# A change to a kernel

A Trainium2 kernel in raw Bass. Each change is traced through the code before it is run; then its result is given, and at the end why.

## The inputs

From the reference program:

~~~python
D_MODEL = 1024
BATCH = 1
SEQ = 1024
DEPTH = 1
N_MIXERS = 4
EPS = 1e-6
LN_EPS = 1e-5
CHUNK = 128
D_FF = 4 * D_MODEL
GM_WIDTH = 2 * D_MODEL
GM_GROUPS = 8
GM_GDIM = GM_WIDTH // GM_GROUPS
S5_WIDTH = D_MODEL
S5_GROUP = 16
S5_GROUPS = S5_WIDTH // S5_GROUP
S5_STATE = 64
S5_DT_MIN = 1e-3
S5_DT_MAX = 1e-1
RET_HEADS = max(4, D_MODEL // 256)
RET_DK = D_MODEL // RET_HEADS
RET_DV = 2 * RET_DK
RET_QD = RET_HEADS * RET_DK
RET_VD = RET_HEADS * RET_DV
ROPE_BASE = 10000.0
SC_WIDTH = D_MODEL
CONV_WIDTH = 3
kernel_name = "interleaved_hybrid_gmlp_s5_retnet_shortconv"
~~~

The reference program's inputs, by name, type and shape:

~~~text
x: float32 [1, 1024, 1024]
norm1_g: float32 [1, 1024]
norm2_g: float32 [1, 1024]
mlp_w1: float32 [1, 1024, 4096]
mlp_w2: float32 [1, 4096, 1024]
final_g: float32 [1024]
a_w_in: float32 [1, 1024, 4096]
a_ln_g: float32 [1, 2048]
a_ws: float32 [1, 8, 128, 128]
a_bs: float32 [1, 8, 128]
a_w_out: float32 [1, 2048, 1024]
b_w_in: float32 [0, 1024, 1024]
b_log_dt: float32 [0, 64]
b_a_re: float32 [0, 64, 64]
b_a_im: float32 [0, 64, 64]
b_b_re: float32 [0, 64, 64, 16]
b_b_im: float32 [0, 64, 64, 16]
b_c_re: float32 [0, 64, 16, 64]
b_c_im: float32 [0, 64, 16, 64]
b_d: float32 [0, 1024]
b_w_glu: float32 [0, 1024, 2048]
c_w_in: float32 [0, 1024, 6144]
c_gn_g: float32 [0, 2048]
c_w_out: float32 [0, 2048, 1024]
d_w_in: float32 [0, 1024, 3072]
d_conv_w: float32 [0, 3, 1, 1024]
d_w_out: float32 [0, 1024, 1024]
~~~

## The kernel

This version passes the check below. Parts that the changes do not touch are left out, as marked.

~~~python
from contextlib import ExitStack
import concourse.bass as bass
from concourse import mybir
F32 = mybir.dt.float32
F32R = mybir.dt.float32r
ALU = mybir.AluOpType
ACT = mybir.ActivationFunctionType
P = 128
T = 1024
D = 1024
W = 2 * D
F = 4 * D
GROUPS = 8
NB = 512
# ... lines 15 to 18 left out
QT = NB // P
# ... lines 20 to 28 left out
STEPPED = {0: [], 4: ["a11", "a12", "s2", "a22"]}
REGIONS = ["a11", "a12", "a22", "s2", "s3", "s4", "s1"]
# ... lines 31 to 41 left out
def unit_double(d, pos, k):
    return (112 if d == 0 else 280 + 56 * (d - 1)) + 8 * pos + k
# ... lines 44 to 65 left out
def trunk(nc, x, norm1_g, norm2_g, mlp_w1, mlp_w2, final_g, a_w_in, a_ln_g, a_ws, a_bs, a_w_out, out):
# ... lines 67 to 73 left out
    with ExitStack() as ctx:
        def at(name, shape, offset, dt=F32):
            return nc.alloc_sbuf_tensor_at(name, shape, dt, offset=offset)
        def sem(name):
            return ctx.enter_context(nc.semaphore(name))
        BASE = 4224
        REGION = 16384
        HALF = 8192
# ... lines 82 to 85 left out
        small_at = v0_at + HALF
        def region(name):
            return BASE + REGION * REGIONS.index(name)
        high = {s: at(f"{s}_high", [P, QT, NB], region(s), F32R) for s in REGIONS}
        low = {s: at(f"{s}_low", [P, QT, NB], region(s) + HALF, F32R) for s in REGIONS}
        raw_a11 = at("raw_a11", [P, QT, NB], region("s3"))
        raw_a21 = at("raw_a21", [P, QT, NB], region("s3") + HALF)
        raw_s3 = at("raw_s3", [P, QT, NB], region("s3") + HALF)
        raw_a12 = at("raw_a12", [P, QT, NB], region("s4"))
        raw_s2 = at("raw_s2", [P, QT, NB], region("s4") + HALF)
        raw_s4 = at("raw_s4", [P, QT, NB], region("s4") + HALF)
        raw_s1 = at("raw_s1", [P, QT, NB], region("s1") + HALF)
        raw_a22 = at("raw_a22", [P, QT, NB], region("a22") + HALF)
        raw_of = {"a12": raw_a12, "s2": raw_s2, "s1": raw_s1, "s3": raw_s3, "s4": raw_s4, "a22": raw_a22}
# ... lines 100 to 106 stand in the diff
        def view(offset, blocks):
            first = (offset - BASE) // 2048
            return memory[:, first:first + blocks, :]
        quarter = [view(q_at + HALF * i, QT) for i in range(4)]
        pair_b11 = view(region("s2"), 2 * QT)
        pair_b12 = view(region("s3"), 2 * QT)
        pair_b22 = view(region("s4"), 2 * QT)
        pair_t2 = view(region("s1"), 2 * QT)
        left3 = view(region("a22"), QT)
        rows = at("rows", [P, MT, D], r_at)
        block_of = {"c11": rows[:, 0:4, 0:NB], "c12": rows[:, 0:4, NB:], "c21": rows[:, 4:8, 0:NB],
                    "c22": rows[:, 4:8, NB:]}
        ring_high = [at(f"ring_high{e}", [P, NB], ring_at + 4096 * e, F32R) for e in range(4)]
        ring_low = [at(f"ring_low{e}", [P, NB], ring_at + 4096 * e + 2048, F32R) for e in range(4)]
# ... lines 121 to 126 left out
        gain_rows = at("gain_rows", [JT, P], v0_at + 4096 + 4 * P)
        ws_t = at("ws_t", [P, GROUPS, P], small_at)
        final_b = at("final_b", [P, D], small_at)
        bias = at("bias", [P, GROUPS, P], small_at + 4096)
        scratch = at("scratch", [P, 2, NB], small_at + HALF)
        tiny_at = [small_at + HALF + 4096]
        def tiny(name, shape):
            size = 4
            for s in shape[1:]:
                size *= s
            t = at(name, shape, tiny_at[0])
            tiny_at[0] += (size + 31) // 32 * 32
            return t
# ... lines 140 to 145 stand in the diff
        neg_g1 = tiny("neg_g1", [P, KT])
        x_sq = tiny("x_sq", [P, 2, MT])
        x_ms = tiny("x_ms", [P, MT])
        x_rms = tiny("x_rms", [P, MT])
        x_rstd = tiny("x_rstd", [P, MT])
        ln_stats = tiny("ln_stats", [P, MT, 4, 6])
        ln_mv = tiny("ln_mv", [P, MT, 2])
        ln_ve = tiny("ln_ve", [P, MT])
        ln_std = tiny("ln_std", [P, MT])
        ln_rstd = tiny("ln_rstd", [P, MT])
        ln_shift = tiny("ln_shift", [P, MT])
        y_sq = tiny("y_sq", [P, 2, MT])
        y_ms_a = tiny("y_ms_a", [P, MT])
# ... lines 159 to 193 left out
        x_landed = {b: sem(f"x_landed_{b}") for b in ("a11_left", "a11_right", "a12", "a21", "a22")}
# ... lines 195 to 204 left out
        final_landed = sem("final_landed")
        g2_landed = sem("g2_landed")
# ... lines 207 to 213 stand in the diff
        out_stored = sem("out_stored")
        last_stored = sem("last_stored")
# ... lines 216 to 219 left out
        low_done = sem("low_done")
        combo_high = sem("combo_high")
        combo_low = sem("combo_low")
        combo_sum = sem("combo_sum")
# ... lines 224 to 268 left out
        def left_index(d, half):
            b = left_buffer(d, half)
            if b == 2:
                return (region("a22") - BASE) // 2048
            return (q_at - BASE) // 2048 + 4 * ((0 if d == 0 else 2) + b)
        def right_index(pos):
            place = {0: "s2", 1: "s2", 2: "s1", 3: "s4", 4: "s3", 5: "s2", 6: "s1"}[pos]
            return (region(place) - BASE) // 2048
# ... lines 277 to 280 left out
        def pair_of(d, pos, k):
            i = left_index(d, 2 * pos + k // 4) + k % 4
            j = right_index(pos) + k
# ... lines 284 to 289 stand in the diff
            eng.wait_ge(drained[bank], fill[what, bank] + 1)
        def y_final(eng, blk):
            for bank in set_of(slot_double(0, Y_FINAL[blk])):
                emptied(eng, ("double", 0, Y_FINAL[blk]), bank)
        def combo_count(n, s, k=3):
            if n == 0:
                return 4 if s == "a11" else 4 + COMBOS.index(s) + 1
            before = ["a11"] + COMBOS
# ... lines 298 to 304 stand in the diff
        @block.tensor
        def _(pe):
# ... lines 307 to 321 left out
            def single_unit(n, pos, k):
# ... lines 323 to 330 left out
                pe.wait_ge(low_done, unit(n, pos, k) + 1)
# ... lines 332 to 345 left out
            def double_unit(d, pos, k):
                pe.wait_ge(low_done, unit_double(d, pos, k) + 1)
                e = (k + 2) % 4
                left, right = (0, 1) if left_first(d, pos, k) else (1, 0)
# ... lines 350 to 357 left out
            def last_units():
                for m in range(4):
                    bank = set_of(slot_double(2, 6))[m]
                    c = slice(m * P, (m + 1) * P)
                    for k in range(4, 8):
                        if m == 0:
                            pe.wait_ge(low_done, unit_double(2, 6, k) + 1)
                        e = pair_entry(2, 6, k)
                        left, right = (0, 1) if left_first(2, 6, k) else (1, 0)
# ... lines 367 to 461 left out
        def _(sp):
            counts = {}
            def load(key, dst, src, signal, name):
                counts[name] = counts.get(name, 0) + 16
                landed[key] = (signal, counts[name])
                sp.dma_start(dst, src).then_inc(signal, 16)
# ... lines 468 to 476 left out
            def load_left(d, half):
# ... lines 478 to 481 left out
                dst = left3 if b == 2 else quarter[(0 if d == 0 else 2) + b]
# ... lines 483 to 486 left out
            def left_freed(d, half):
                if half >= 3:
                    old = half - 3
                    sp.wait_ge(low_done, unit_double(d, old // 2, 4 * (old % 2) + 3) + 1)
                elif d == 2:
                    old = half + 11
                    sp.wait_ge(low_done, unit_double(1, old // 2, 4 * (old % 2) + 3) + 1)
# ... lines 494 to 496 left out
                else:
                    n = 3 if d == 0 else 7
                    sp.wait_ge(low_done, unit(n, 4 + half, 3) + 1)
            def store_sum(n, s, src):
                sp.dma_start(sums_of(n, s), src).then_inc(sum_stored[s], 16)
# ... lines 502 to 509 left out
            def store_block(n, blk):
                block_ready(n, blk)
                if kind(n) == "v":
                    sp.dma_start(v_of(n, blk), block_of[blk]).then_inc(v_stored[blk], 16)
                else:
                    store_sum(n, {"c11": "a11", "c22": "a22", "c12": "a12"}[blk], block_of[blk])
            def store_s(n, i):
                s, src = [("s3", spare[:, :, :]), ("s1", block_of["c21"]), ("s2", block_of["c22"]),
# ... lines 518 to 533 left out
            def single(n):
# ... lines 535 to 541 left out
                if kind(n) == "u":
                    if prev in SUMMED:
                        sp.wait_ge(sum_stored["s3"], 16 * (SUMMED.index(prev) + 1))
# ... lines 545 to 547 left out
                if kind(n) == "u":
                    if prev in SUMMED:
                        sp.wait_ge(sum_stored["s1"], stored("s1", prev))
# ... lines 551 to 554 left out
                sp.wait_ge(low_done, unit(n, 3, 3) + 1)
# ... lines 556 to 575 left out
                if n not in (3, 7):
                    sp.wait_ge(low_done, unit(n, 4, 3) + 1)
# ... lines 578 to 580 left out
                    sp.wait_ge(low_done, unit(n, 5, 3) + 1)
# ... lines 582 to 592 left out
                if n not in (3, 7):
                    sp.wait_ge(low_done, unit(n, 6, 3) + 1)
# ... lines 595 to 604 left out
            def load_rows(d, blk):
                load(("rows", d, blk), block_of[blk],
                     {"c11": x_v[:, 0:4, 0:NB], "c12": x_v[:, 0:4, NB:], "c21": x_v[:, 4:8, 0:NB],
                      "c22": x_v[:, 4:8, NB:]}[blk] if d == 0 else y_of(blk), rows_landed[blk], f"rows_{blk}")
            def load_quads(b, blk, dst):
# ... lines 610 to 622 stand in the diff
                    load_left(d, half)
                if d < 2:
# ... lines 625 to 627 left out
                    left(2)
                    if d == 0:
                        left(4)
                    store_s(n, 0)
                    sp.wait_ge(sum_stored["a11"], last)
                    if d == 1:
                        sp.wait_ge(y_stored["c11"], 16)
                    load_rows(d, "c11")
# ... lines 636 to 639 left out
                    if d == 0:
# ... lines 641 to 644 left out
                        sp.wait_ge(low_done, unit_double(0, 1, 7) + 1)
# ... lines 646 to 670 left out
                if d > 0:
                    sp.wait_ge(low_done, unit_double(d, 1, 7) + 1)
# ... lines 673 to 676 left out
                if d == 0:
                    sp.wait_ge(t_summed, t_sum(3, 3))
                    load_weight(4, "b11")
                    sp.wait_ge(low_done, unit(3, 6, 3) + 1)
# ... lines 681 to 684 left out
                if d == 1:
                    sp.wait_ge(low_done, unit_double(1, 3, 7) + 1)
# ... lines 687 to 690 left out
                if d == 1:
                    sp.wait_ge(low_done, unit_double(1, 4, 7) + 1)
                    load_pair(2, "b12")
                if d == 0:
                    y_final(sp, "c12")
                    sp.dma_start(y_of("c12"), block_of["c12"]).then_inc(y_stored["c12"], 16)
                left(11)
                if d == 0:
                    load_quads("a11", "c12", quad_a11)
                left(12)
                if d == 1:
                    sp.wait_ge(low_done, unit_double(1, 5, 7) + 1)
# ... lines 703 to 705 left out
                left(13)
# ... lines 707 to 709 left out
                if d == 0:
                    y_final(sp, "c22")
# ... lines 712 to 724 stand in the diff
            load_x("a11_left", 0, 0, NB // 2)
            sp.dma_start(quarter[0][:, 0:1, :], weight(0, "b11")[:, 0:1, :]).then_inc(first_landed, 16)
            load_x("a11_right", 0, NB // 2, NB // 2)
            load(("b11", 0), quarter[0][:, 1:4, :], weight(0, "b11")[:, 1:4, :], quarter_landed[0], "quarter0")
            load_x("a12", 0, NB, NB)
            load_weight(0, "b12")
            load_x("a21", 4, 0, NB)
            load_x("a22", 4, NB, NB)
# ... lines 733 to 739 left out
            sp.dma_start(g2_fours[:, :, :], norm2_g.rearrange("a (h p j) -> p (a h) j", h=2, j=4)).then_inc(g2_landed, 16)
# ... lines 741 to 756 left out
        def _(act):
# ... lines 758 to 765 left out
            def split_high(n, pos, k):
# ... lines 767 to 773 left out
                if n == 4 and pos == 0 and k < 2:
                    act.wait_ge(unit_begun, done(unit_double(0, 6, 6)))
# ... lines 776 to 784 left out
            def split_pair_high(d, pos, k):
# ... lines 786 to 790 left out
                else:
                    act.wait_ge(*landed["left", d, 2 * pos + h])
# ... lines 793 to 804 left out
                elif (d, pos, k) == (2, 6, 7):
                    act.wait_ge(low_done, unit_double(2, 4, 7) + 1)
# ... lines 807 to 818 left out
            def evict_turned(blk, banks, steps=range(4)):
                dst = {"a11": raw_a11, "a12": raw_a12, "a21": raw_a21, "a22": raw_a22}[blk]
                kb = int(blk[2]) - 1
                for k in steps:
                    f = 4 * kb + k
                    filled(act, ("turn", 0, blk), banks[k])
                    if blk == "a11":
                        act.wait_ge(combo_low, k + 1)
                    nc.scalar.activation(dst[:, k, :], ps[:, banks[k], :], ACT.Copy, scale=g1[:, f:f + 1])\
                      .then_inc(drained[banks[k]], 1)
            def first_high(k):
# ... lines 830 to 866 stand in the diff
            def snap(n, i):
                pos, blk = [(0, "c11"), (2, "c12"), (3, "c22")][i]
# ... lines 869 to 872 left out
                elif n == 4:
                    act.wait_ge(y_stored[blk], 16)
                elif n > 2:
                    act.wait_ge(s_summed, s_sum(n - 1, 0))
                    act.wait_ge(sum_stored[["a11", "s4", "s2"][i]], stored(["a11", "s4", "s2"][i], n - 1))
# ... lines 878 to 889 left out
            def activate(n, blk):
                banks = chain_set(n)
                if blk == "c21":
# ... lines 893 to 897 left out
                    elif n > 4:
                        act.wait_ge(sum_stored["s1"], stored("s1", n - 1))
                if kind(n) == "v":
                    act.wait_ge(x_inverted, 1)
                    for m in range(4):
                        src = finished(n, blk, m)
# ... lines 904 to 916 left out
                for m in range(4):
                    src = finished(n, blk, m)
                    nc.scalar.activation(block_of[blk][:, m, :], src, ACT.Relu)\
                      .then_inc(drained[banks[m]] if blk == "c21" else relued, 1)
                for m in range(4):
# ... lines 922 to 925 left out
                    nc.scalar.activation(block_of[blk][:, m, :], block_of[blk][:, m, :], ACT.Square).then_inc(acted, 1)
            def normalise(n, blk):
# ... lines 928 to 931 left out
                for m in range(4):
                    c = slice(4 * tb + m, 4 * tb + m + 1)
                    nc.scalar.activation(held[:, m, :], held[:, m, :], ACT.Identity, bias=ln_shift[:, c],
                                         scale=ln_rstd[:, c]).then_inc(normed, 1)
            def square_rows(d, blk, sums, signal, steps=range(4)):
                tb, fb = int(blk[1]) - 1, int(blk[2]) - 1
                pos = Y_FINAL[blk]
                if blk == "c12":
                    act.wait_ge(sum_stored["s3"], 32 if d == 0 else 16 * len(SUMMED))
# ... lines 941 to 944 left out
            def single(n):
                if n == 0:
                    evict_turned("a12", set_of(1))
                    high_combo(0, "a12")
# ... lines 949 to 951 left out
                    evict_turned("a22", set_of(1))
# ... lines 953 to 955 left out
                    snap(0, 0)
# ... lines 957 to 962 stand in the diff
                    split_high(4, 1, 3)
                else:
# ... lines 965 to 968 left out
                    else:
                        activate(n - 1, "c21")
# ... lines 971 to 980 stand in the diff
                    snap(n, 0)
# ... lines 982 to 987 left out
                if n in (0, 4):
                    high_combo(n, "s1")
                split_high(n, 3, 1)
                if n == 0:
                    high_combo(0, "s3")
# ... lines 993 to 1044 left out
            def double(d):
                for pos in range(7):
# ... lines 1047 to 1053 left out
                    if pos == 6 and d == 2:
                        square_rows(2, "c11", o_sq, o_squared, (0, 1))
                    split_pair_high(d, pos, 5)
                    if pos == 6 and d == 2:
                        square_rows(2, "c11", o_sq, o_squared, (2, 3))
                        act.wait_ge(o_step, 2)
                        nc.scalar.activation(o_rms[:, 0:4], o_ms[:, :], ACT.Sqrt).then_inc(o_rooted, 1)
# ... lines 1061 to 1074 stand in the diff
                    for k in range(4):
                        if pos < 6 or d == 1:
                            split_pair_high(d, pos + 1, k)
                        elif d == 0:
# ... lines 1079 to 1081 left out
            def square_x(steps, first, end):
                for m in steps:
                    if (m, first) in ((0, NB), (4, 0)):
                        act.wait_ge(x_landed["a12" if m == 0 else "a21"], 16)
                    if m == 4:
                        act.wait_ge(x_landed["a22"], 16)
# ... lines 1088 to 1123 left out
            for i, m in enumerate((4, 5, 6, 7)):
                square_rows(2, "c21", o_sq, o_squared, [i])
                act.wait_ge(o_squared, 9 + m)
                nc.scalar.activation(o_rms[:, m:m + 1], o_sq[:, 0, m:m + 1], ACT.Sqrt, bias=o_ms_a[:, m:m + 1],
                                     scale=1.0 / D).then_inc(o_rooted, 1)
# ... lines 1129 to 1132 left out
        def _(dve):
# ... lines 1134 to 1154 left out
                    nc.vector.tensor_tensor(block_of["c21"][:, m, :], ps[:, bank, :], scale_b[:, 1, :], ALU.mult)\
# ... lines 1156 to 1158 left out
            def split_low(n, pos, k):
                if pos == 7:
                    n, pos = n + 1, 0
                dve.wait_ge(high_done, unit(n, pos, k) + 1)
                nc.vector.tensor_tensor(ring_low[k][:, :], right_place(n, pos)[:, k, :],
                                        ring_high[k][:, :].bitcast(F32), ALU.subtract).then_inc(low_done, 1)
            def split_pair_low(d, pos, k):
# ... lines 1166 to 1168 left out
                dve.wait_ge(high_done, unit_double(d, pos, k) + 1)
                nc.vector.tensor_tensor(pair_low[e][:, :, :], pair_of(d, pos, k), pair_high[e][:, :, :].bitcast(F32),
                                        ALU.subtract).then_inc(low_done, 1)
# ... lines 1172 to 1176 left out
            def sum_t(n, i):
                q = {b: quarter[i][:, :, :] for b, i in places(n).items()}
                if i == 0:
                    dve.wait_ge(*landed["b12", n])
                    dve.wait_ge(low_done, unit(n, 0, 3) + 1)
                    args = q["b11"], q["b12"], q["b11"]
                elif i == 1:
                    dve.wait_ge(*landed["b22", n])
                    dve.wait_ge(t_summed, t_sum(n, 0))
                    dve.wait_ge(low_done, unit(n, 1, 3) + 1)
# ... lines 1187 to 1190 left out
                else:
                    dve.wait_ge(*landed["b21 again", n])
                    dve.wait_ge(low_done, unit(n, 2, 3) + 1)
                    args = q["b21"], q["b11"], q["b21"]
                nc.vector.tensor_tensor(*args, ALU.subtract).then_inc(t_summed, 1)
            def sum_t_double(d, i, h):
                c = slice(4 * h, 4 * h + 4)
                if i == 0:
                    dve.wait_ge(*landed["b11", d, h])
                    dve.wait_ge(*landed["b12", d, h])
                    dve.wait_ge(low_done, unit_double(d, 0, 4 * h + 3) + 1)
# ... lines 1202 to 1209 left out
                else:
                    dve.wait_ge(*landed["b21", d, h])
                    dve.wait_ge(low_done, unit_double(d, 2, 4 * h + 3) + 1)
                    args = pair_t2[:, c], pair_b11[:, c], pair_t2[:, c]
                nc.vector.tensor_tensor(*args, ALU.subtract).then_inc(t_summed, 1)
            def first_low(k):
                dve.wait_ge(combo_high, k + 1)
                nc.vector.scalar_tensor_tensor(out=low["a11"][:, k, :], in0=ps[:, 4 + k, :], scalar=g1[:, k:k + 1],
                                               in1=high["a11"][:, k, :].bitcast(F32), op0=ALU.mult, op1=ALU.subtract)\
                  .then_inc(combo_low, 1)
            def low_a11(n, k):
                dve.wait_ge(combo_high, (10 if n == 4 else 0) + k + 1)
                nc.vector.tensor_tensor(low["a11"][:, k, :], raw_a11[:, k, :], high["a11"][:, k, :].bitcast(F32),
                                        ALU.subtract).then_inc(combo_low, 1)
            def low_turned(s):
                for k in range(4):
                    dve.wait_ge(combo_high, combo_count(4, s, k))
                    nc.vector.scalar_tensor_tensor(out=low[s][:, k, :], in0=raw_of[s][:, k, :],
                                                   scalar=g2_fours[:, 0, k:k + 1],
                                                   in1=high[s][:, k, :].bitcast(F32), op0=ALU.mult, op1=ALU.subtract)\
                      .then_inc(combo_low, 1)
            def low_step(n, s, k):
                dve.wait_ge(combo_high, combo_count(n, s, k))
                nc.vector.tensor_tensor(low[s][:, k, :], raw_of[s][:, k, :], high[s][:, k, :].bitcast(F32),
                                        ALU.subtract).then_inc(combo_low, 1)
            def low_combo(n, s):
# ... lines 1236 to 1248 stand in the diff
                        for bank in set_of(1):
                            emptied(dve, ("turn", 0, blk), bank)
                    args = raw_s2[:, :, :], raw_a22[:, :, :], raw_s3[:, :, :], ALU.subtract
                elif s == "s1":
                    dve.wait_ge(combo_sum, combo_sum_count(n, "s2"))
                    args = raw_s1[:, :, :], raw_s2[:, :, :], raw_a11[:, :, :], ALU.add
                else:
# ... lines 1256 to 1273 stand in the diff
                if blk in ("c12", "c22") and kind(n) == "u":
                    dve.wait_ge(p5_added, n - 1)
                for m in range(4):
# ... lines 1277 to 1279 left out
                    nc.vector.tensor_tensor(block_of[blk][:, m, :], ps[:, bank, :], block_of[blk][:, m, :], ALU.add)\
                      .then_inc(drained[bank], 1)
            ADD_TO = ["c11", "c22", "c12", "c12", "c22", "c11", "c21"]
            def add_rows(d, pos, steps=range(4)):
# ... lines 1284 to 1290 left out
                for m in steps:
# ... lines 1292 to 1296 left out
                    if d == 0:
                        nc.vector.tensor_tensor(piece, ps[:, bank, :], piece, ALU.add).then_inc(drained[bank], 1)
                    else:
                        nc.vector.scalar_tensor_tensor(
                            out=piece, in0=ps[:, bank, :], scalar=y_r2[:, 4 * tb + m:4 * tb + m + 1], in1=piece,
                            op0=ALU.mult, op1=ALU.add).then_inc(drained[bank], 1)
# ... lines 1303 to 1325 left out
            def gate_product(n, blk, m):
# ... lines 1327 to 1333 left out
                nc.vector.tensor_tensor(block_of[blk][:, m, :], scratch[:, j % 2, :], block_of[blk][:, m, :],
                                        ALU.mult).then_inc(gated, 1)
# ... lines 1336 to 1344 left out
            def sum_s(n, i):
                last = SUMMED.index(n)
                c = block_of
                if i == 0:
# ... lines 1349 to 1352 left out
                    if last:
                        dve.wait_ge(sum_stored["s3"], 16 * last)
                    args = spare[:, :, :], c["c11"], c["c21"], ALU.subtract
                elif i == 1 and n == 3:
                    dve.wait_ge(gated, block_piece(1, "c21", 3))
                    dve.wait_ge(low_done, unit_double(0, 0, 3) + 1)
# ... lines 1359 to 1361 left out
                elif i == 2 and n == 3:
                    dve.wait_ge(low_done, unit_double(0, 1, 3) + 1)
                    dve.wait_ge(s_summed, s_sum(n, 0))
                    args = left3[:, :, :], c["c22"], spare[:, :, :], ALU.subtract
                elif i == 2:
                    dve.wait_ge(sum_stored["a22"], 16 * (last + 1))
                    dve.wait_ge(s_summed, s_sum(n, 0))
                    args = c["c22"], c["c22"], spare[:, :, :], ALU.subtract
                else:
                    dve.wait_ge(sum_stored["a12"], 16 * (last + 1))
                    dve.wait_ge(s_summed, s_sum(n, 2))
                    s2 = left3[:, :, :] if n == 3 else c["c22"]
                    args = c["c12"], c["c12"], s2, ALU.subtract
                nc.vector.tensor_tensor(*args).then_inc(s_summed, 1)
            def single(n):
                prev = n - 1 if n not in (0, 4) else -1
                summed = prev in SUMMED
                if n == 0:
                    sum_t(0, 0)
                    low_combo(0, "a12")
# ... lines 1382 to 1385 left out
                    sum_combo(0, "s2")
                    split_low(0, 1, 2)
# ... lines 1388 to 1396 stand in the diff
                    split_low(n, 1, 1)
                    if kind(prev) == "u":
                        gate(prev, "c21")
                    split_low(n, 1, 2)
                    split_low(n, 1, 3)
                sum_t(n, 1)
# ... lines 1403 to 1417 stand in the diff
                    sum_combo(0, "s1")
                if summed:
                    sum_s(prev, 1)
                split_low(n, 2, 2)
                if n == 4:
                    low_step(4, "s2", 3)
                    sum_combo(4, "s1")
# ... lines 1425 to 1429 left out
                if n == 2:
# ... lines 1431 to 1435 left out
                    nc.vector.tensor_scalar(ln_ve[:, :], ln_mv[:, :, 1], LN_EPS, None, ALU.add).then_inc(ln_step, 1)
# ... lines 1437 to 1439 left out
                    nc.vector.scalar_tensor_tensor(out=ln_shift[:, :], in0=ln_mv[:, :, 0], scalar=-1.0,
                                                   in1=ln_rstd[:, :], op0=ALU.mult, op1=ALU.mult).then_inc(ln_step, 1)
# ... lines 1442 to 1445 left out
                if kind(n) == "u":
                    scale_u(n, "c11")
                split_low(n, 3, 1)
                if n == 0:
                    low_combo(0, "s3")
# ... lines 1451 to 1454 left out
                    nc.vector.tensor_tensor(x_ms[:, :], x_sq[:, 0, :], x_sq[:, 1, :], ALU.add).then_inc(x_summed, 1)
                    dve.wait_ge(x_rooted, 1)
                    nc.vector.reciprocal(x_rstd[:, :], x_rms[:, :]).then_inc(x_inverted, 1)
                if summed:
                    sum_s(prev, 3)
# ... lines 1460 to 1465 stand in the diff
                    for i in range(2):
                        bank = other_set(1)[2 + i]
# ... lines 1468 to 1540 left out
            def double(d):
# ... lines 1542 to 1579 left out
                for pos in range(1, 7):
                    if d == 1 and pos == 1:
                        dve.wait_ge(y_squared, 16)
                        nc.vector.tensor_scalar(y_ms_a[:, :], y_sq[:, 1, :], 1.0 / D, EPS, ALU.mult, ALU.add)\
                          .then_inc(y_step, 1)
                        dve.wait_ge(y_step, 1)
                        nc.vector.scalar_tensor_tensor(out=y_ms[:, :], in0=y_sq[:, 0, :], scalar=1.0 / D,
                                                       in1=y_ms_a[:, :], op0=ALU.mult, op1=ALU.add).then_inc(y_step, 1)
# ... lines 1588 to 1590 left out
                    late = d == 0 and pos < 3
                    if not late:
# ... lines 1593 to 1598 stand in the diff
                            if k in (5, 6):
                                sum_t_double(0, 1, k - 5)
                        elif k < 6 and pos in (1, 2, 4):
# ... lines 1602 to 1609 stand in the diff
                              .then_inc(o_step, 1)
                            dve.wait_ge(final_landed, 16)
                            finish_first()
# ... lines 1613 to 1620 stand in the diff
                            split_pair_low(d, pos + 1, k)
                            if (d, pos, k) == (0, 1, 1):
# ... lines 1623 to 1625 left out
                        elif d == 0:
                            split_low(3, 7, k)
            def finish_first():
                dve.wait_ge(o_squared, 12)
                dve.wait_ge(o_step, 1)
                nc.vector.scalar_tensor_tensor(out=o_ms[:, :], in0=o_sq[:, 0, 0:4], scalar=1.0 / D,
                                               in1=o_ms_a[:, 0:4], op0=ALU.mult, op1=ALU.add).then_inc(o_step, 1)
# ... lines 1633 to 1636 left out
            def finish_a(m):
                nc.vector.scalar_tensor_tensor(out=rows[:, m, 0:NB], in0=rows[:, m, 0:NB], scalar=o_rstd[:, m:m + 1],
                                               in1=final_b[:, 0:NB], op0=ALU.mult, op1=ALU.mult).then_inc(o_done, 1)
            filled(dve, "g1", 7)
            nc.vector.tensor_scalar(neg_g1[:, :], ps[:, 7, 0:KT], -1.0, None, ALU.mult).then_inc(gains_negated, 1)
# ... lines 1642 to 1670 left out
        def _(pool):
# ... lines 1672 to 1675 left out
            nc.gpsimd.memset(eps[:, :], EPS).then_inc(eps_set, 1)
            nc.gpsimd.memset(x_sq[:, 1, 4:MT], 0.0).then_inc(squares_cleared, 1)
# ... lines 1678 to 1686 stand in the diff
                nc.gpsimd.tensor_tensor(rows[:, m, NB:], rows[:, m, NB:], final_b[:, NB:], ALU.mult)\
                  .then_inc(o_multiplied, 1)
# ... lines 1689 to 1704 left out
~~~

## The check

Each version is built for the chip and then run in the instruction-level simulator with its race detector on. The run must end, and the outputs must be finite and agree with the reference within bounds. A version can fail by a data race, a semaphore race, a deadlock, NaN or inf, wrong values, a read of memory that it has not written, or a refusal by the build. The simulator fills memory that was never written with NaN and refuses most reads of bytes that still belong to an earlier tile.

## Change 1, to the kernel above

~~~diff
--- before.py
+++ after.py
@@ -100,7 +100,7 @@
         quad_a11 = at("quad_a11", [P, 4 * QT, P], region("a11"))
         quad_a21 = at("quad_a21", [P, 4 * QT, P], region("a22") + HALF)
         quad_a12 = at("quad_a12", [P, 4 * QT, P], region("s2"))
-        quad_a22 = at("quad_a22", [P, 4 * QT, P], region("s2") + HALF)
+        quad_a22 = at("quad_a22", [P, 4 * QT, P], region("s1"))
         junk = at("junk", [P, 4, NB], region("s1"))
         junk_low = at("junk_low", [P, 4, NB], region("a22"))
         memory = at("left_and_right", [P, (r_at - BASE) // 2048, NB], BASE)
@@ -140,6 +140,7 @@
         ident = tiny("ident", [P, P])
         gains = tiny("gains", [P, KT + JT])
         g2_fours = tiny("g2_fours", [P, 2, QT])
+        neg_g2 = tiny("neg_g2", [P, QT])
         g1, ln_g = gains[:, 0:KT], gains[:, KT:]
         table_load = tiny("table_load", [P, 1])
         eps = tiny("eps", [P, 1])
@@ -207,7 +208,7 @@
         quads_landed = {b: sem(f"quads_landed_{b}") for b in ("a11", "a21", "a12", "a22")}
         y_turned = sem("y_turned")
         y_scaled = sem("y_scaled")
-        s3_pooled = sem("s3_pooled")
+        g2_negated = sem("g2_negated")
         v_stored = {b: sem(f"v_stored_{b}") for b in BLOCKS}
         y_stored = {b: sem(f"y_stored_{b}") for b in BLOCKS}
         sum_stored = {s: sem(f"sum_stored_{s}") for s in REGIONS}
@@ -284,6 +285,11 @@
             i, j = min(i, j), max(i, j)
             return memory[:, i:j + 1:j - i, :]
         Y_FINAL = {"c12": 3, "c22": 4, "c11": 5, "c21": 6}
+        def move_quads(eng, b, blk, dst, quadrants):
+            for q in quadrants:
+                for r in range(4):
+                    eng.dma_start(dst[32 * q:32 * q + 32, r:4 * QT:4, :],
+                                  block_of[blk][32 * r:32 * r + 32, :, P * q:P * q + P]).then_inc(quads_landed[b], 16)
         def filled(eng, what, bank):
             eng.wait_ge(full[bank], fill[what, bank] + 1)
         def emptied(eng, what, bank):
@@ -298,7 +304,7 @@
             before = sum(4 if b in STEPPED[n] else 1 for b in before[:before.index(s)])
             return 10 + before + (k if s in STEPPED[n] else 0) + 1
         def combo_sum_count(n, s, k=3):
-            return {"s2": 1, "s1": 2, "s4": 3}[s] if n == 0 else {"s2": 3 + k + 1, "s1": 8, "s4": 8 + k + 1}[s]
+            return {"s2": 1, "s1": 2, "s4": 3}[s] if n == 0 else                 {"s3": 3 + k + 1, "s2": 7 + k + 1, "s1": 12, "s4": 12 + k + 1}[s]
         def u_scaled_count(n, blk):
             return 3 * (n - 2) + BLOCKS.index(blk) + 1
         block = ctx.enter_context(nc.Block())
@@ -610,13 +616,6 @@
                 sp.wait_ge(y_stored[blk], 16)
                 for q in range(4):
                     sp.dma_start(dst[32 * q:32 * q + 32, :, :], y_quadrant(blk, q)).then_inc(quads_landed[b], 16)
-            def move_quads(b, blk, dst):
-                y_final(sp, blk)
-                for q in range(4):
-                    for r in range(4):
-                        sp.dma_start(dst[32 * q:32 * q + 32, r:4 * QT:4, :],
-                                     block_of[blk][32 * r:32 * r + 32, :, P * q:P * q + P])\
-                          .then_inc(quads_landed[b], 16)
             def double(d):
                 def left(half):
                     left_freed(d, half)
@@ -712,13 +711,16 @@
                     sp.dma_start(y_of("c22"), block_of["c22"]).then_inc(y_stored["c22"], 16)
                     load_quads("a21", "c22", quad_a21)
                     sp.wait_ge(low_done, unit_double(0, 5, 7) + 1)
-                    move_quads("a12", "c11", quad_a12)
+                    y_final(sp, "c11")
+                    move_quads(sp, "a12", "c11", quad_a12, range(4))
                     sp.dma_start(y_of("c11"), block_of["c11"]).then_inc(y_stored["c11"], 16)
                     sp.wait_ge(low_done, unit_double(0, 6, 3) + 1)
                     load_weight(4, "b12")
                     sp.wait_ge(low_done, unit_double(0, 6, 7) + 1)
                     load_weight(4, "b22")
-                    move_quads("a22", "c21", quad_a22)
+                    y_final(sp, "c21")
+                    sp.wait_ge(low_done, unit_double(0, 6, 7) + 1)
+                    move_quads(sp, "a22", "c21", quad_a22, (0, 1))
                     sp.dma_start(y_of("c21"), block_of["c21"]).then_inc(y_stored["c21"], 16)
             def load_x(blk, t, f, width):
                 sp.dma_start(rows[:, t:t + 4, f:f + width], x_v[:, t:t + 4, f:f + width]).then_inc(x_landed[blk], 16)
@@ -830,37 +832,32 @@
                 filled(act, ("turn", 0, "a11"), 4 + k)
                 nc.scalar.activation(high["a11"][:, k, :], ps[:, 4 + k, :], ACT.Copy, scale=g1[:, k:k + 1])\
                   .then_inc(combo_high, 1)
-            def scale_y(blk):
-                i, raw = {"a11": (0, raw_a11), "a21": (1, raw_a21)}[blk]
+            def scale_a11():
                 act.wait_ge(g2_landed, 16)
-                act.wait_ge(y_turned, i + 1)
                 for k in range(4):
-                    nc.scalar.activation(raw[:, k, :], raw[:, k, :], ACT.Copy,
-                                         scale=g2_fours[:, 2 - int(blk[2]), k:k + 1]).then_inc(y_scaled, 1)
+                    act.wait_ge(y_turned, k + 1)
+                    nc.scalar.activation(raw_a11[:, k, :], raw_a11[:, k, :], ACT.Copy,
+                                         scale=g2_fours[:, 1, k:k + 1]).then_inc(y_scaled, 1)
             def high_a11():
                 for k in range(4):
                     act.wait_ge(y_scaled, k + 1)
                     nc.scalar.activation(high["a11"][:, k, :], raw_a11[:, k, :], ACT.Copy).then_inc(combo_high, 1)
             def high_turned(s):
-                act.wait_ge(y_turned, {"a12": 3, "a22": 4}[s])
                 if s == "a12":
                     act.wait_ge(unit_begun, done(unit_double(0, 6, 5)))
                 for k in range(4):
+                    act.wait_ge(y_turned, {"a12": 8, "a22": 12}[s] + k + 1)
                     nc.scalar.activation(high[s][:, k, :], raw_of[s][:, k, :], ACT.Copy,
                                          scale=g2_fours[:, 0, k:k + 1]).then_inc(combo_high, 1)
+            def high_step(n, s, k):
+                act.wait_ge(combo_sum, combo_sum_count(n, s, k))
+                nc.scalar.activation(high[s][:, k, :], raw_of[s][:, k, :], ACT.Copy).then_inc(combo_high, 1)
             def high_combo(n, s):
                 if s in ("a12", "a22"):
                     for bank in set_of(1):
                         emptied(act, ("turn", 0, s), bank)
-                elif s in STEPPED[n]:
-                    for k in range(4):
-                        act.wait_ge(combo_sum, combo_sum_count(n, s, k))
-                        nc.scalar.activation(high[s][:, k, :], raw_of[s][:, k, :], ACT.Copy).then_inc(combo_high, 1)
-                    return
-                elif (n, s) == (4, "s3"):
-                    act.wait_ge(s3_pooled, 1)
-                else:
-                    act.wait_ge(combo_sum, combo_sum_count(n, "s1" if s == "s3" else s))
+                else:
+                    act.wait_ge(combo_sum, combo_sum_count(n, "s1" if (n, s) == (0, "s3") else s))
                 if (n, s) == (0, "s1"):
                     act.wait_ge(x_squared, 8)
                 nc.scalar.activation(high[s][:, :, :], raw_of[s][:, :, :], ACT.Copy).then_inc(combo_high, 1)
@@ -957,6 +954,9 @@
                 elif n == 4:
                     high_turned("a12")
                     split_high(4, 1, 0)
+                    y_final(act, "c21")
+                    act.wait_ge(low_done, unit_double(0, 6, 7) + 1)
+                    move_quads(act, "a22", "c21", quad_a22, (2, 3))
                     split_high(4, 1, 1)
                     square_rows(0, "c21", y_sq, y_squared)
                     split_high(4, 1, 2)
@@ -971,10 +971,17 @@
                         split_high(n, 1, 0)
                     for k in range(1, 4):
                         split_high(n, 1, k)
-                if n in (0, 4):
-                    high_combo(n, "s2")
+                if n == 0:
+                    high_combo(0, "s2")
+                if n == 4:
+                    high_step(4, "s2", 0)
+                    high_step(4, "s2", 1)
                 split_high(n, 2, 0)
+                if n == 4:
+                    high_step(4, "s2", 2)
                 split_high(n, 2, 1)
+                if n == 4:
+                    high_step(4, "s2", 3)
                 if n == 0:
                     square_x((0, 1, 2, 3), NB, D)
                 else:
@@ -1061,14 +1068,12 @@
                     if pos == 4 and d != 1:
                         square_rows(d, "c12", y_sq if d == 0 else o_sq, y_squared if d == 0 else o_squared)
                     if pos == 5 and d == 0:
-                        scale_y("a11")
+                        scale_a11()
                     split_pair_high(d, pos, 6)
                     if pos == 5 and d == 0:
                         high_a11()
                     if pos == 5 and d != 1:
                         square_rows(d, "c22", y_sq if d == 0 else o_sq, y_squared if d == 0 else o_squared)
-                    if pos == 6 and d == 0:
-                        scale_y("a21")
                     split_pair_high(d, pos, 7)
                     if pos == 6 and d == 0:
                         square_rows(0, "c11", y_sq, y_squared)
@@ -1236,13 +1241,13 @@
                 dve.wait_ge(combo_high, combo_count(n, s))
                 nc.vector.tensor_tensor(low[s][:, :, :], raw_of[s][:, :, :], high[s][:, :, :].bitcast(F32),
                                         ALU.subtract).then_inc(combo_low, 1)
-            def turn_y(blk):
+            def turn_y(blk, steps=range(4)):
                 src, dst = {"a11": (quad_a11, raw_a11), "a21": (quad_a21, raw_a21), "a12": (quad_a12, raw_a12),
                             "a22": (quad_a22, raw_a22)}[blk]
                 dve.wait_ge(quads_landed[blk], 64 if blk in ("a11", "a21") else 256)
                 dve.wait_ge(low_done, unit_double(0, 3 if blk == "a12" else 4, 7) + 1)
-                nc.vector.transpose(dst[:, :, :].rearrange("p j t -> p (j t)"),
-                                    src[:, :, :].rearrange("p t (i j) -> p j t i", j=4)).then_inc(y_turned, 1)
+                for j in steps:
+                    nc.vector.transpose(dst[:, j, :], src[:, :, j:P:4]).then_inc(y_turned, 1)
             def sum_combo(n, s):
                 if s == "s2":
                     for blk in ("a22", "a21"):
@@ -1256,18 +1261,22 @@
                     dve.wait_ge(combo_sum, combo_sum_count(n, "s1"))
                     args = raw_s4[:, :, :], raw_a12[:, :, :], raw_s2[:, :, :], ALU.subtract
                 nc.vector.tensor_tensor(*args).then_inc(combo_sum, 1)
-            def sum_turned(s):
-                if s == "s2":
-                    dve.wait_ge(y_turned, 4)
-                    dve.wait_ge(s3_pooled, 1)
-                    out, left, right = raw_s2, raw_a22, raw_s3
-                else:
-                    dve.wait_ge(combo_sum, combo_sum_count(4, "s1"))
-                    out, left, right = raw_s4, raw_a12, raw_s2
-                for k in range(4):
-                    nc.vector.scalar_tensor_tensor(out=out[:, k, :], in0=left[:, k, :], scalar=g2_fours[:, 0, k:k + 1],
-                                                   in1=right[:, k, :], op0=ALU.mult, op1=ALU.subtract)\
-                      .then_inc(combo_sum, 1)
+            def sum_turned(s, steps=range(4)):
+                for k in steps:
+                    if s == "s3":
+                        dve.wait_ge(y_turned, 4 + k + 1)
+                        dve.wait_ge(y_scaled, k + 1)
+                        dve.wait_ge(g2_negated, 1)
+                        out, left, gain, right, op = raw_s3, raw_a21, neg_g2, raw_a11, ALU.add
+                    elif s == "s2":
+                        dve.wait_ge(y_turned, 12 + k + 1)
+                        dve.wait_ge(combo_sum, combo_sum_count(4, "s3", k))
+                        out, left, gain, right, op = raw_s2, raw_a22, g2_fours[:, 0, :], raw_s3, ALU.subtract
+                    else:
+                        dve.wait_ge(combo_sum, combo_sum_count(4, "s1"))
+                        out, left, gain, right, op = raw_s4, raw_a12, g2_fours[:, 0, :], raw_s2, ALU.subtract
+                    nc.vector.scalar_tensor_tensor(out=out[:, k, :], in0=left[:, k, :], scalar=gain[:, k:k + 1],
+                                                   in1=right[:, k, :], op0=ALU.mult, op1=op).then_inc(combo_sum, 1)
             def add_block(n, blk):
                 pos = {"c11": 1, "c22": 4, "c12": 5}[blk]
                 kept = {"c11": 0, "c22": 3, "c12": 2}[blk]
@@ -1388,9 +1397,14 @@
                     split_low(0, 1, 3)
                 elif n == 4:
                     low_turned("a12")
+                    split_low(4, 1, 0)
                     sum_t(4, 0)
-                    for k in range(4):
-                        split_low(4, 1, k)
+                    split_low(4, 1, 1)
+                    for k in range(2):
+                        turn_y("a22", [k])
+                        sum_turned("s2", [k])
+                    split_low(4, 1, 2)
+                    split_low(4, 1, 3)
                 else:
                     split_low(n, 1, 0)
                     sum_t(n, 0)
@@ -1403,15 +1417,18 @@
                 if n == 0:
                     low_combo(0, "s2")
                 if n == 4:
-                    turn_y("a22")
-                    sum_turned("s2")
                     low_step(4, "s2", 0)
                 split_low(n, 2, 0)
                 if n == 4:
+                    turn_y("a22", [2])
+                    sum_turned("s2", [2])
                     low_step(4, "s2", 1)
                 if summed:
                     sum_s(prev, 0)
                 split_low(n, 2, 1)
+                if n == 4:
+                    turn_y("a22", [3])
+                    sum_turned("s2", [3])
                 if n == 4:
                     low_step(4, "s2", 2)
                 if n == 0:
@@ -1460,6 +1477,9 @@
                 if n > 0:
                     split_low(n, 3, 2)
                 if n == 1:
+                    dve.wait_ge(g2_landed, 16)
+                    nc.vector.tensor_scalar(neg_g2[:, :], g2_fours[:, 1, :], -1.0, None, ALU.mult)\
+                      .then_inc(g2_negated, 1)
                     bank = other_set(1)[1]
                     filled(dve, "gains", bank)
                     nc.vector.tensor_copy(ln_g, ps[:, bank, 0:JT]).then_inc(drained[bank], 1)
@@ -1593,6 +1613,8 @@
                         add_rows(d, pos - 1)
                     if d == 0 and pos == 5:
                         turn_y("a11")
+                    if d == 0 and pos == 6:
+                        turn_y("a21")
                     for k in range(4, 8):
                         split_pair_low(d, pos, k)
                         if d == 0 and pos == 1:
@@ -1602,8 +1624,8 @@
                             sum_t_double(d, {1: 1, 2: 2, 4: 3}[pos], k - 4)
                         if d == 0 and pos == 6:
                             low_a11(4, k - 4)
-                        if d == 0 and pos == 6 and k == 5:
-                            turn_y("a21")
+                        if d == 0 and pos == 6 and k in (5, 6):
+                            sum_turned("s3", [2 * k - 10, 2 * k - 9])
                         if d == 2 and pos == 6 and k == 5:
                             dve.wait_ge(o_squared, 8)
                             nc.vector.tensor_scalar(o_ms_a[:, :], o_sq[:, 1, :], 1.0 / D, EPS, ALU.mult, ALU.add)\
@@ -1613,8 +1635,10 @@
                     if late:
                         add_rows(d, pos - 1)
                     if pos == 6 and d == 0:
-                        turn_y("a12")
+                        turn_y("a12", [0, 1, 2])
                     for k in range(4):
+                        if pos == 6 and d == 0 and k == 1:
+                            turn_y("a12", [3])
                         if pos == 6 and d == 0 and k == 2:
                             add_rows(0, 6)
                         if pos < 6 or d == 1:
@@ -1678,9 +1702,6 @@
             pool.wait_ge(ws_landed, 16)
             nc.gpsimd.affine_select(out=ws_nat[:, :, :], in_=ws_nat[:, :, :], compare_op=ALU.is_ge, fill=0.0, base=0,
                                     pattern=[[0, GROUPS], [-1, P]], channel_multiplier=1).then_inc(ws_masked, 1)
-            pool.wait_ge(y_scaled, 8)
-            nc.gpsimd.tensor_tensor(raw_s3[:, :, :], raw_a11[:, :, :], raw_a21[:, :, :], ALU.subtract)\
-              .then_inc(s3_pooled, 1)
             pool.wait_ge(final_landed, 16)
             for m in range(MT):
                 pool.wait_ge(o_squared, m + 1)
~~~

### Trace

**1. The hunks, in order.**
- `quad_a22` moves from `region("s2") + HALF` to `region("s1")`, 8192 bytes.
- New tiny `neg_g2`, [128, 4] fp32.
- Semaphore `s3_pooled` is replaced by `g2_negated`.
- `move_quads` becomes shared and takes an engine and a list of quadrants.
- `combo_sum_count(4, ...)`: s3 is 4..7, s2 is 8..11, s1 is 12, s4 is 13..16.
- SP moves quadrants 0 and 1 of a22; ACT moves 2 and 3 inside its `single(4)`.
- `scale_y` becomes `scale_a11`. `high_turned` waits per step. `high_step` is new.
- `high_combo` loses its STEPPED and pooled branches.
- ACT interleaves the four s2 steps with `split_high(4, 2, ...)`.
- `turn_y` runs as four transposes, each incrementing `y_turned`.
- `sum_turned` gains s3 and per-step waits.
- DVE order changes in `single(4)` and in `double(0)`, positions 5 and 6. `neg_g2` is computed at n == 1.
- Pool loses its s3 subtraction.

**2. `y_turned`.** DVE issues a11 (pos 5), a21 (start of pos 6), a12 steps 0-2, a12 step 3 at k == 1, then a22 in `single(4)`. The counts are 1..4, 5..8, 9..12, 13..16. `scale_a11` waits k+1. `sum_turned("s3")` waits `4 + k + 1`, `high_turned` waits `8 + k + 1` for a12 and `12 + k + 1` for a22, and `sum_turned("s2")` waits `12 + k + 1`. All agree.

**3. `combo_sum`.** n = 0 leaves 3 (s2, s1, s4). s3 step 0 gives 4 and step 3 gives 7. s2 gives 8..11, s1 gives 12, s4 gives 13..16. At k = 5, `[2 * k - 10, 2 * k - 9]` is [0, 1]; at k = 6 it is [2, 3], so each s3 step runs once. `sum_combo(4, "s1")` waits 11, and `high_combo(4, "s3")` waits 7 through `combo_sum_count(n, s)` with k = 3. Only DVE increments, in this order.

**4. Arithmetic.** Before: s3 = g·a11 − g·a21, with gain row 1 for both (`2 - int(blk[2])` with '1'). Now raw_a11 is scaled in place with row 1, and s3 = raw_a21·(−g) + raw_a11. That is the same value. s2 = a22·g0 − s3, as before. raw_s3 and raw_a21 both sit at `region("s3") + HALF`, so step k works in place on identical bytes. No printed line reads a scaled a21 any longer.

**5. The transpose.** The old input "p t (i j) -> p j t i" with j = 4 has at step j the elements 4i + j. `src[:, :, j:P:4]` is [128, 16, 32] with the same elements, and `dst[:, j, :]` holds 512. The old call also paired a flat destination with a multi-dimensional source, so the form is not new. Each step holds 16 whole 32×32 blocks in each group of 32 partitions, and 4 × 512 = 2048 covers the tile.

**6. Does a partial wait let `high_a11` overwrite quad_a11?** `high["a11"]` is `region("a11")`, which is quad_a11. `high_a11` waits only `y_scaled >= k + 1`. Yet ACT runs `scale_a11()` in full first, and its last trip waits `y_turned >= 4`. All four transposes have then read the quad, so the first high write is safe.

**7. Is region s1 free when quad_a22 lands?** It held pair_t2, read at pos 6 (`6: "s1"`) by ACT and DVE splits. Both movers wait `low_done >= unit_double(0, 6, 7) + 1`, and each low split waits its high split, so both readers are done. `junk` also lies there. The guard `if (n, s) == (0, "s1"): act.wait_ge(x_squared, 8)` ties it to the x squares of n = 0. Could `square_rows(0, "c21", ...)` write it? Its output line is left out; its wait on `sum_stored["s3"]` guards `spare`, the buffer `store_s` stores from for s3.

**8. What overwrites quad_a22?** The next printed writer is `high["s1"]`, by ACT, after `combo_sum` 12. That sum waits 11, and 11 waits `y_turned` 16. raw_s1 is in the other half. The old home, `low["s2"]`, now gets `low_step(4, "s2", 0)` before transposes 2 and 3 of a22. The move to s1 makes this legal. `high["s2"]` covers quad_a12, whose transposes precede combo_sum 8 on DVE.

**9. Two queues on `quads_landed["a22"]`.** SP issues 2 × 4 DMAs and ACT 2 × 4: 16 × 16 = 256, exactly what `turn_y` waits. Only the full total passes, so a mix of completions cannot satisfy it early. The destinations are partitions 0-63 and 64-127, disjoint. Source c21 is complete because both engines call `y_final(..., "c21")`, waiting for the drains of `add_rows(0, 6)`. The Trainium skill's DMA page allows plain copies from ACT or SP and treats the full count as landed.

**10. Other bytes in s2 and a22.** raw_a22 shares bytes with quad_a21. By then DVE has waited `y_turned` 8 in the last s3 step, so quad_a21 has been read. The later low of a22 works in place after `high_turned("a22")`. `high["s3"]` covers raw_a11. ACT writes it after its s1 step waited `combo_sum` 12, which is after the last read of raw_a11. The placement of the a22 calls is left out.

**11. Can the new order deadlock at pos 5 and 6?** `turn_y("a21")` at the start of pos 6 needs SP's load after c22. That needs `add_rows(0, 4)`, done at DVE's pos 5, and `left(13)`, which waits low of (0, 5, 3), also done. s3 waits `y_scaled` from ACT at pos 5 and `g2_negated` from n == 1. No cycle appears. The a12 quads need `add_rows(0, 5)` and low (0, 5, 7), both before pos 6's turns.

**12. `single(4)`, hand run.** ACT: high a12, high (1,0), waits `y_final`, issues 8 DMAs, high (1,1). DVE has done `add_rows(0, 6)` at k == 2 before `single(4)`, so that wait ends. DVE: low a12, low (1,0), `sum_t`, low (1,1), a22 steps 0 and 1 (combo_sum 8, 9), low (1,2), (1,3). ACT steps s2 0 and 1, then high (2,0). DVE: low s2 0, low (2,0), a22 step 2 (10), low s2 1, low (2,1). ACT's step s2 2 needs 10, which comes before DVE's low (2,1). Step 3 needs 11, before DVE's low s2 2. `combo_high` keeps its order, since no other combo stands between those steps.

**13. Does `split_low(4, 1, 0)` before `sum_t(4, 0)` read a changed operand or block?** The `else` branch has the same pair order for other n, with `right_place(n, pos)` general in n. `sum_t(n, 0)` writes b11 after unit (n, 0, 3), while the b12 and b22 loads do not depend on it. `split_high`'s waits are partly hidden; one on `t_summed` at pos 1 would already stop that branch. This closes on the printed structure.

**14. `neg_g2`.** DVE waits `g2_landed` 16, writes [128, 4] from `g2_fours[:, 1, :]`, and increments. `sum_turned("s3")` waits it. A [P, 1] fp32 SBUF scalar is legal on DVE. It adds 32 bytes; the offsets and several tinies are left out, so the total cannot be formed.

**15. Removed Pool work.** The dropped waits are `y_scaled` 8 and `s3_pooled`. Printed users of `s3_pooled` are gone, and `y_scaled` now ends at 4. Pool's next wait, `final_landed`, stands alone.

**16. Weighing.** Counts, addresses and order all close. The riskiest new access is the write of quad_a22 into region s1 from two queues. It closes by `wait_ge(low_done, unit_double(0, 6, 7) + 1)` before it, and by the 256 wait and `combo_sum` 12 after it. The hidden output of `square_rows` and the hidden tiny total remain small risks. The forecast is a pass.

Verdict before the run: it passes the check (chance of passing: 86 in 100).

### Result

The version passed the check. It also gave the right result on a Trainium2 chip.

## Why change 1 passed

A near version failed with a data race:

~~~text
RaceCondition: Single-core race (core 0)
READ(quad_a22_74) without proper synchronization with prior op WRITE(s2_low_59) which is DVE instruction #463, but this READ is only synchronized with DVE instructions through #462.
Prior Instruction I-9764 : DVE TensorTensor wait:S[combo_high]>=19 out=[dt.float32r@s2_low_59_set:[[2048, 128], [1, 512]]] in=[dt.float32@raw_s2_67_set:[[2048, 128], [1, 512]], dt.float32@s2_high_52_set:[[2048, 128], [1, 512]]] op=AluOpType.subtract  update:S[combo_low]++1
[cut]
~~~

From that version to this one:

~~~diff
--- before.py
+++ after.py
@@ -101,5 +101,5 @@
         quad_a21 = at("quad_a21", [P, 4 * QT, P], region("a22") + HALF)
         quad_a12 = at("quad_a12", [P, 4 * QT, P], region("s2"))
-        quad_a22 = at("quad_a22", [P, 4 * QT, P], region("s2") + HALF)
+        quad_a22 = at("quad_a22", [P, 4 * QT, P], region("s1"))
         junk = at("junk", [P, 4, NB], region("s1"))
         junk_low = at("junk_low", [P, 4, NB], region("a22"))
@@ -720,4 +720,5 @@
                     load_weight(4, "b22")
                     y_final(sp, "c21")
+                    sp.wait_ge(low_done, unit_double(0, 6, 7) + 1)
                     move_quads(sp, "a22", "c21", quad_a22, (0, 1))
                     sp.dma_start(y_of("c21"), block_of["c21"]).then_inc(y_stored["c21"], 16)
@@ -955,5 +956,5 @@
                     split_high(4, 1, 0)
                     y_final(act, "c21")
-                    act.wait_ge(low_done, unit_double(0, 5, 7) + 1)
+                    act.wait_ge(low_done, unit_double(0, 6, 7) + 1)
                     move_quads(act, "a22", "c21", quad_a22, (2, 3))
                     split_high(4, 1, 1)
~~~

The easiest place to break is where a22 is now turned in pieces. DVE runs `turn_y("a22", [k])` and `sum_turned("s2", [k])` for steps 0 and 1, then `low_step(4, "s2", 0)`, and only then `turn_y("a22", [2])` and later `[3]`. Each turn reads `src[:, :, j:P:4]`, which touches all 16 blocks of `quad_a22`, so the whole quad must survive until step 3.

`quad_a22 = at(..., region("s1"))` keeps it alive. In the near version it stood at `region("s2") + HALF`, the bytes of `low["s2"]`. The message names that pair: a read of `quad_a22_74` against the TensorTensor that writes `s2_low_59` after `combo_high` >= 19. With a11 and a12 counted as four each, `combo_count(4, "s2", 0)` is 10 + 8 + 0 + 1 = 19, so this is low step 0. Its order against the read was missing, and a wait alone would have left the read on overwritten data (not run).

Region s1 holds `pair_t2`, which position 6 still reads. ACT's wait therefore rises to `unit_double(0, 6, 7) + 1`. SP already waited for that value before `load_weight(4, "b22")`, so its new wait adds nothing. The old ACT wait with the new address was not run. These overlap rules come from the code's offsets.

The trace in hindsight. The forecast was right. Step 8 decided it: it saw `low_step(4, "s2", 0)` fall before transposes 2 and 3 and named the move to s1 as what makes this legal. Step 7 closed the old tenant of that region. No step that carries the verdict is false. Step 1 lists position 5 among the places where the DVE order changes, but there `turn_y("a11")` keeps its place and only becomes four transposes; the order changes at position 6. Step 7 on the output of `square_rows`, step 10 on the place of the a22 and s3 calls, step 13 on the hidden waits of `split_high`, and step 14 on the space total rested on left-out lines. The pass settles those doubts for the simulator and the build, and the stated chip run gave the right result.

To carry over. When a whole-tile read is split into strided steps interleaved with other writes, check that the source's bytes stay free until the last step, and that a new home's last readers are waited for by every engine that fills it.
